# A change to a kernel

A Trainium2 kernel in Tile. Each change is traced through the code before it is run; then its result is given, and at the end why.

## The inputs

From the reference program:

~~~python
D_MODEL = 1024
BATCH = 1
SEQ = 1024
DEPTH = 1
CHUNK = 64
Q_BLOCK = 128
EPS = 1e-6
POOL_WIDTH = D_MODEL // 4
POOL_WINDOWS = (2, 4, 8, 16)
POOL_GROUPS = len(POOL_WINDOWS)
POOL_GROUP = POOL_WIDTH // POOL_GROUPS
GLA_WIDTH = D_MODEL // 4
GLA_HEADS = 4
GLA_HEAD_DIM = GLA_WIDTH // GLA_HEADS
GLA_GATE_RANK = 16
GLA_TAU = 16.0
FOX_WIDTH = D_MODEL - POOL_WIDTH - GLA_WIDTH
FOX_HEAD_DIM = 64
FOX_HEADS = FOX_WIDTH // FOX_HEAD_DIM
D_FF = ((-(-8 * D_MODEL // 3)) + 255) // 256 * 256
IN_SIZES = (POOL_WIDTH,
            GLA_WIDTH, GLA_WIDTH, GLA_WIDTH, GLA_WIDTH,
            GLA_GATE_RANK,
            FOX_WIDTH, FOX_WIDTH, FOX_WIDTH,
            FOX_HEADS)
IN_WIDTH = sum(IN_SIZES)
N_MIXERS = 3
PLE_DIM = 256
MLA_HEADS = 16
MLA_Q_LORA = 384
MLA_KV_LORA = 256
MLA_NOPE = 64
MLA_ROPE = 32
MLA_V = 64
MLA_WIDTH = MLA_HEADS * MLA_V
MLA_IN = MLA_Q_LORA + MLA_KV_LORA + MLA_ROPE + MLA_WIDTH
ROPE_THETA = 10000.0
CONV_WIDTH = 3
CONV_DIM = D_MODEL
def setup_inputs(seed=0):
    out = dict(first_inputs(seed))
    for name, value in second_inputs(seed + 1).items():
        if name != "x":
            out[name + "_2"] = value
    return out
def setup_inputs(seed=0):
    import zlib
    import numpy as np
    out = dict(_drawn_inputs(seed))
    spreads = {}
    factors = {'ln1': 3.611,
     'b_a': 4.171,
     'gla_gn': 8.0,
     'ln2': 4.472,
     'ln_f': 2.897,
     'norm_g_2': 8.0,
     'mla_q_norm_2': 8.0,
     'mla_kv_norm_2': 8.0,
     'p_2': 4.55,
     'ple_proj_2': 4.549,
     'ple_gate_2': 8.0}
    for name, (base, spread) in spreads.items():
        noise = np.random.default_rng([zlib.crc32(name.encode()), seed]).standard_normal(out[name].shape)
        drawn = base * np.exp(spread * noise) if base else spread * noise
        out[name] = __import__('jax').numpy.asarray(drawn.astype(out[name].dtype))
    for name, factor in factors.items():
        out[name] = (out[name] * factor).astype(out[name].dtype)
    return out
~~~

## The kernel

This version passes the check below. Parts that the changes do not touch are left out, as marked.

~~~python
from contextlib import ExitStack
import numpy as np
import concourse.bass as bass
import concourse.tile as tile
from concourse import mybir
from concourse.masks import make_identity
F32 = mybir.dt.float32
F32R = mybir.dt.float32r
I32 = mybir.dt.int32
AF = mybir.ActivationFunctionType
ALU = mybir.AluOpType
AX = mybir.AxisListType
PSUM = bass.MemoryType.PSUM
DRAM = bass.MemoryType.DRAM
P = 128
T = 1024
D = 1024
EPS = 1e-6
NEG = -1.0e30
SCALE = float(np.float32(96 ** -0.5))
def f(ap):
    return ap.bitcast(F32)
class K:
# ... lines 24 to 26 left out
    def pool(self, name, bufs=1, space=None, side=None):
        kw = {}
        if space is not None:
            kw["space"] = space
        else:
            if side:
                kw["side"] = side
        if space is not DRAM:
            kw["reuse_waits"] = "tile"
        return self.tc.tile_pool(name=name, bufs=bufs, **kw)
    def dump(self, name, ap, dst=None):
        if name in self.dbg:
            d = self.dbg[name]
            self.nc.sync.dma_start(d if dst is None else dst(d), ap)
    def split(self, hi, lo, src, scale=None):
        nc = self.nc
        if scale is None:
            nc.scalar.copy(hi, src)
            nc.vector.tensor_tensor(lo, src, f(hi), ALU.subtract)
        else:
            nc.scalar.activation(hi, src, AF.Copy, scale=scale)
            nc.vector.scalar_tensor_tensor(lo, src, scale, f(hi), ALU.mult, ALU.subtract)
    def mm3(self, ps, lh, ll, rh, rl, first, last):
        mm = self.nc.tensor.matmul
        mm(ps, lh, rh, start=first, stop=False)
        mm(ps, lh, rl, start=False, stop=False)
        mm(ps, ll, rh, start=False, stop=last)
# ... lines 54 to 61 left out
    def to_T(self, h, tb, hi, lo, pp, tag="tp"):
# ... lines 63 to 69 left out
    def t16(self):
        return [self.big.tile([P, 8, 512], F32R, tag="t16", name="t16") for _ in range(4)]
    def load_w(self, src, n, pool, hi_tag="whi", lo_tag="wlo", st_tag="wst", bufs=None):
# ... lines 73 to 75 left out
        kw = {} if bufs is None else {"bufs": bufs}
        hi = pool.tile([P, n], F32R, tag=hi_tag, name="whi", **kw)
        lo = pool.tile([P, n], F32R, tag=lo_tag, name="wlo", **kw)
        self.split(hi, lo, st[:, :n])
        return hi, lo
    def run(self):
        with ExitStack() as ctx:
# ... lines 83 to 86 left out
            else:
                self.v_cm.close()
# ... lines 89 to 95 left out
            else:
                self.big_cm.close()
    def consts(self, ctx):
        nc = self.nc
        cp = ctx.enter_context(self.pool("cp"))
        self.cp = cp
        self.dp = ctx.enter_context(self.pool("dp", space=DRAM))
        self.sm = ctx.enter_context(self.pool("sm", bufs=4))
        self.open_big()
        self.stage = ctx.enter_context(self.pool("stage", bufs=2))
# ... lines 106 to 130 left out
    def phase0(self):
        nc, I = self.nc, self.I
        dp = self.dp
        hT = self.t16()
        self.hi, self.lo = [hT[0], hT[2]], [hT[1], hT[3]]
        hi, lo = self.hi, self.lo
# ... lines 137 to 140 left out
        with ExitStack() as ctx:
            wp = ctx.enter_context(self.pool("w0", bufs=2))
            pm = ctx.enter_context(self.pool("pm", bufs=5, space=PSUM))
            pt = ctx.enter_context(self.pool("pt", bufs=3, space=PSUM))
            gp = ctx.enter_context(self.pool("graw"))
            gv = gp.tile([P, 8, 256], F32, tag="gv", name="gv")
            sg = gp.tile([P, 8, 256], F32, tag="sg", name="sg")
# ... lines 148 to 156 stand in the diff
                    st = self.stage.tile([P, 1024], F32, tag="wst", name="wst")[:, :m * n]
                    nc.sync.dma_start(st, I[f"win_m{u}"][:, k0 * n:(k0 + m) * n])
# ... lines 159 to 170 stand in the diff
                xs = []
                def load_x(tb):
                    x = xp.tile([P, 1024], F32, tag="x", name="x", bufs=4)
                    nc.sync.dma_start(x, I["x"][tb * P:(tb + 1) * P, :])
                    xs.append(x)
                load_x(0)
                g1 = self.bcast(xp, "ln1", 1024)
                w0 = unit_w(tw, 0, 272)
                load_x(1)
                for tb in range(8):
# ... lines 181 to 186 left out
                    self.to_T(h, tb, hi, lo, pt)
                    if tb == 1:
                        w1 = unit_w(tw, 1, 264)
                    if tb == 3:
                        self.load_consts()
                for tb in range(8):
                    ps = unit(w0, 272, tb)
                    nc.scalar.copy(gv[:, tb, :], ps[:, :256])
                    nc.vector.tensor_copy(ex[:, tb, 0:16], ps[:, 256:272])
                    ps = unit(w1, 264, tb)
# ... lines 197 to 201 left out
            def fetch():
                if order:
                    ready.append((order[0], self.load_w(I["win_s"][order.pop(0)], 1024, wp)))
            def proj(blk):
                if not ready:
                    fetch()
                n, w = ready.pop(0)
                assert n == blk
                fetch()
                whi, wlo = [t.rearrange("p (a b) -> p a b", b=P) for t in w]
                for c in range(2):
                    ps = pm.tile([P, 512], F32, tag="mm", name="mm")
                    for kb in range(8):
                        self.mm3(ps, whi[:, kb, :], wlo[:, kb, :], hi[c][:, kb, :], lo[c][:, kb, :],
                                 kb == 0, kb == 7)
                    yield c, ps
            def fox_block(n):
                p, j = n // 2, n % 2
                for c, ps in proj(6 + n):
                    th = wp.tile([P, 512], F32R, tag="fh", name="fh")
                    tl = wp.tile([P, 512], F32R, tag="fl", name="fl")
                    self.split(th, tl, ps, 0.125 if j == 0 else None)
                    nc.sync.dma_start(f(self.qk_s[p][2 * j])[:, c * 512:c * 512 + 512], f(th))
                    nc.sync.dma_start(f(self.qk_s[p][2 * j + 1])[:, c * 512:c * 512 + 512], f(tl))
            with ExitStack() as c2:
                ga = c2.enter_context(self.pool("ga"))
                pl = c2.enter_context(self.pool("pl"))
# ... lines 229 to 233 left out
                for c in range(2):
                    ps = pt.tile([P, 4, P], F32, tag="tp", name="tps")
                    for k in range(4):
                        nc.tensor.transpose(ps[:72, k, :], ex[:, 4 * c + k, :], self.ident)
                    cs = slice(c * 512, c * 512 + 512)
                    nc.vector.tensor_copy(alow[:, cs], ps[0:16].rearrange("p a b -> p (a b)"))
                    nc.scalar.copy(ff[:, cs], ps[64:72].rearrange("p a b -> p (a b)"))
                with self.pool("gl") as gl:
                    G = self.gla_consts(gl, gmask)
                    las = [self.gla_decay(gl, b, w_a_up, pm, alow) for b in range(2)]
                    qk = []
                    for b in range(2):
# ... lines 246 to 251 left out
                        qk.append((q, k))
# ... lines 253 to 255 left out
                    for b in range(2):
# ... lines 257 to 260 left out
                        us.append(u)
# ... lines 262 to 264 left out
                    for n, st in enumerate(steps):
                        if isinstance(st, int):
                            fox_block(st)
                        else:
                            next(st, None)
                        if n in (1, 4):
                            self.pool_mix(pl, wp, pm, n // 4, us[n // 4], wpool)
# ... lines 272 to 287 stand in the diff
        nc.scalar.activation(e, e, AF.Exp, scale=-1.0)
        nc.scalar.activation(e, e, AF.Ln, bias=1.0)
        nc.vector.scalar_tensor_tensor(out, x, 0.0, e, ALU.min, ALU.subtract)
    def fox_gate(self, gl, ff):
# ... lines 292 to 301 left out
        self.split(fh, fl, F)
# ... lines 303 to 313 left out
    def gla_decay(self, gl, b, w_a_up, pm, alow):
# ... lines 315 to 317 left out
        for c in range(2):
            ps = pm.tile([P, 512], F32, tag="mm", name="mm")
# ... lines 320 to 323 left out
    def gla(self, gl, G, b, q, k, la, pt, gv, sg):
# ... lines 325 to 327 left out
        cb = slice(b * P, (b + 1) * P)
# ... lines 329 to 348 left out
        for hh in range(2):
            r = slice(hh * 64, hh * 64 + 64)
            at.append(gl.tile([P, 8, P], F32, tag="ge", name="at", bufs=2))
            nc.gpsimd.memset(at[hh], 0.0)
            for g in range(2):
                pa = pt.tile([P, 4, P], F32, tag="tp", name="pa")
                for j in range(4):
                    ts = slice((g * 4 + j) * P, (g * 4 + j + 1) * P)
                    nc.tensor.matmul(pa[:, j, :], ki[r, ts], qi[r, ts], start=True, stop=True)
# ... lines 358 to 362 left out
            ps = pt.tile([P, 4, P], F32, tag="tp", name="tps")
# ... lines 364 to 368 left out
        S = []
        for t in ("gqi", "gki"):
            S.append(gl.tile([P, 8, P], F32, tag=t, name="gS"))
            nc.gpsimd.memset(S[-1], 0.0)
        for g in range(2):
            pk = [pt.tile([P, 4, P], F32, tag="tp", name="pk") for _ in range(2)]
# ... lines 375 to 389 left out
        mh = gl.tile([P, T], F32R, tag="la", name="mh", bufs=2)
        ml = gl.tile([P, T], F32R, tag="bc", name="ml")
        os = []
        for g in range(2):
            gs = slice(g * 4, g * 4 + 4)
            po = pt.tile([P, 4, P], F32, tag="tp", name="po")
            for j in range(4):
                tb = g * 4 + j
                for hh in range(2):
                    hs = slice(hh * 64, hh * 64 + 64)
                    nc.tensor.matmul(po[:, j, hs], at[hh][:, tb, :], gv[:, tb, b * P + hh * 64:b * P + hh * 64 + 64],
                                     start=(hh == 0), stop=False, skip_group_check=True)
# ... lines 402 to 421 left out
            os.append(o)
        yield
        for g in range(2):
            o = os[g]
            ps = pt.tile([P, 4, P], F32, tag="tp", name="tps")
            for j in range(4):
                nc.tensor.transpose(ps[:, j, :], o[:, j, :], self.ident)
            cs = slice(g * 512, g * 512 + 512)
            self.split(mh[:, cs], ml[:, cs], ps.rearrange("p a b -> p (a b)"))
        nc.scalar.dma_start(f(self.mix_s[2 + b][0]), f(mh))
        nc.scalar.dma_start(f(self.mix_s[2 + b][1]), f(ml))
        yield
    def pool_mix(self, gl, wp, pm, b, u, wpool):
        nc = self.nc
        s = gl.tile([P, 16 + T], F32, tag="ps", name="ps")
        s2 = gl.tile([P, 16 + T], F32, tag="ps2", name="ps2")
        def add(o, a, c, w, r=slice(0, P)):
# ... lines 439 to 441 left out
        lo_, up = slice(0, 64), slice(64, P)
# ... lines 443 to 458 left out
        self.split(wh, wl, wpool[:, b, :])
        for c in range(2):
            cs = slice(c * 512, c * 512 + 512)
            dh = wp.tile([P, 512], F32R, tag="fh", name="pdh")
            dl = wp.tile([P, 512], F32R, tag="fl", name="pdl")
            self.split(dh, dl, u[:, 16 + c * 512:16 + c * 512 + 512])
            ps = pm.tile([P, 512], F32, tag="mm", name="mm")
            self.mm3(ps, wh, wl, dh, dl, True, True)
            mh = wp.tile([P, 512], F32R, tag="fh", name="pmh")
            ml = wp.tile([P, 512], F32R, tag="fl", name="pml")
# ... lines 469 to 475 stand in the diff
            if h < len(heads) and h not in H:
                H[h] = heads[h]()
            return H.get(h)
        def logits(h, u):
            qk, V, og, r0, l, done = head(h)
            S = pp.tile([P, 1024], F32, tag="S", name="S", bufs=2)
            res = []
            for i in u:
                n = (i + 1) * P
                o = 512 * (i % 2) if len(u) == 2 else P if i == 4 else 0
                qk(i, S, o)
# ... lines 487 to 493 stand in the diff
            Pt = ap.tile([P, 1024], F32, tag="P", name="P", bufs=lead + 1)
            for i, (S, m, l) in zip(u, res):
                o = 512 * (i % 2) if len(u) == 2 else 0
                nc.scalar.activation(Pt[:, o:o + (i + 1) * P], S, AF.Exp, bias=m, accum_out=l)
            probs[h, u] = Pt
        def pv_tiles(h, g):
            if (h, g) not in tiles:
                tiles[h, g] = [(ap.tile([P, 8, P], F32R, tag="pth", name="pth", bufs=npt),
                                ap.tile([P, 8, P], F32R, tag="ptl", name="ptl", bufs=npt))
                               for _ in range((2 * g + 5) // 4)]
            return tiles[h, g]
        def turn(h, u):
            g = u[0] // 2
            tt = pv_tiles(h, g)
            Pt = probs.pop((h, u))
            last = 2 * g + 1
            if len(u) == 2:
                blk = [(i, j) for j in range(last + 1) for i in u if j <= i]
            else:
                blk = [(u[0], j) for j in range(u[0] + 1)]
            for b0 in range(0, len(blk), 4):
                bl = blk[b0:b0 + 4]
                ps = pp.tile([P, 4, P], F32, tag="tp", name="tps", bufs=4)
# ... lines 517 to 520 left out
                if len(u) == 2:
                    th, tl = tt[0]
                    self.split(th[:, b0:b0 + w, :], tl[:, b0:b0 + w, :], ps[:, :w, :])
                else:
# ... lines 525 to 527 left out
                    w2 = w - 1 if bl[-1][1] == last else w
                    if w2:
                        v = [t.rearrange("p (a b) c -> p a b c", b=2)[:, :w2, x, :] for t in (th, tl)]
                        self.split(v[0], v[1], ps[:, :w2, :])
                    if w2 < w:
                        self.split(th[:, 2 * w2, :], tl[:, 2 * w2, :], ps[:, w2, :])
        def values(h, g):
            qk, V, og, r0, l, done = H[h]
            t_ = tiles.pop((h, g))
            O = pp.tile([P, 512], F32, tag="tp", name="O", bufs=4)[:, :256]
            last = 2 * g + 1
            for j in range(last + 1):
                c = slice(P, 256) if j == last else slice(0, 256)
                s = slice(2 * (j % 4), 2 * (j % 4) + (1 if j == last else 2))
                v = V(j)
                for k in range(2):
                    nc.tensor.matmul(O[:, c], v, t_[j // 4][k][:, s, :].rearrange("p a b -> p (a b)"),
                                     start=(j == 0 and k == 0), stop=(j == last and k == 1))
            t = ap.tile([64, 256], F32, tag="ot", name="ot", bufs=1)
            nc.scalar.copy(t, O[64:P, :])
            nc.vector.tensor_tensor(og()[r0:r0 + 64, g * 256:(g + 1) * 256], O[0:64, :], t, ALU.add)
            if g == 3 and done is not None:
                done()
        units = [(h, u) for h in range(len(heads)) for u in ((0, 1), (2, 3), (4,), (5,), (6,), (7,))]
# ... lines 552 to 561 stand in the diff
                    values(h, u[-1] // 2)
    def spans(self, n, o):
        e = 512 - o % 512
        return [(0, min(n, e))] + ([(e, n)] if n > e else [])
    def recip_rows(self, ap, pp, l, name):
# ... lines 567 to 569 left out
        ps = pp.tile([P, 4, P], F32, tag="tp", name="tps", bufs=4)
# ... lines 571 to 575 left out
        rb = ap.tile([P, T], F32, tag="rb", name="rb", bufs=1)
        for a in range(2):
            nc.sync.dma_start(rb[a * 64:(a + 1) * 64, :], d[a:a + 1, :].to_broadcast([64, T]))
        return rb
    def recip_psum(self, ap, pp, l):
# ... lines 581 to 583 left out
        rw = ap.tile([P, T], F32, tag="rb", name="rw", bufs=1)
        rv = rw.rearrange("p (i a b) -> p a i b", a=2, b=64)
        for a in range(2):
            nc.vector.tensor_copy(rv[:, a], rl[:, a, :].rearrange("p (a b) -> p a b", b=1).to_broadcast([P, 8, 64]))
        ps = pp.tile([P, 1024], F32, tag="S", name="S", bufs=2)
        for i in range(8):
            nc.tensor.matmul(ps[:, i * P:(i + 1) * P], rw[:, i * P:(i + 1) * P], self.ident, start=True, stop=True)
# ... lines 591 to 599 stand in the diff
                    nc.sync.dma_start(f(self.ml[c])[:, k, :], f(self.mix_s[k][1])[:, c * 512:c * 512 + 512])
        with ExitStack() as ctx:
            ap = ctx.enter_context(self.pool("fa", bufs=2))
            pp = ctx.enter_context(self.pool("fps", space=PSUM))
            pairs = {}
            def head(h):
                p, hh = h // 2, h % 2
                if hh == 0:
                    pairs[p] = (ap.tile([P, T], F32, tag="og", name="og"),
                                self.sm.tile([P, 2, 8], F32, tag="l", name="l", bufs=2))
                og, l = pairs[p]
                qh_s, ql_s, kh_s, kl_s = [f(t) for t in self.qk_s[p]]
                r = slice(hh * 64, hh * 64 + 64)
                Q1 = ap.tile([P, T], F32R, tag="Q1", name="Q1")
                K1 = ap.tile([P, T], F32R, tag="K1", name="K1")
                Q2 = ap.tile([68, T], F32R, tag="Q2", name="Q2")
                K2 = ap.tile([68, T], F32R, tag="K2", name="K2")
                for dst, src in ((Q1[0:64], qh_s[r]), (Q1[64:P], qh_s[r]), (K1[0:64], kh_s[r]),
                                 (K1[64:P], kl_s[r]), (Q2[0:64], ql_s[r]), (K2[0:64], kh_s[r]),
                                 (Q2[64:68], f(self.aq_s)[h]), (K2[64:68], f(self.ak_s)[h])):
                    self.last = nc.sync.dma_start(f(dst), src)
                def qk(i, S, o):
                    n = (i + 1) * P
                    qs = slice(i * P, n)
                    for a, b in self.spans(n, o):
                        diag = b == n
                        nc.tensor.matmul(S[:, o + a:o + b], Q1[:, qs], K1[:, a:b], start=True, stop=False)
                        nc.tensor.matmul(S[:, o + a:o + b], Q2[:, qs], K2[:, a:b], start=False, stop=not diag)
                        if diag:
                            nc.tensor.matmul(S[:, o + i * P:o + n], self.identr, self.cmask, start=False, stop=True)
                def done():
                    if p < 3:
                        rb = self.recip_rows(ap, pp, l, f"frl{p}")
# ... lines 633 to 651 stand in the diff
            self.dump("mixl", f(self.ml[c]).rearrange("p a b -> p (a b)"), lambda d: d[c])
    def norm_T(self, x, g, pool, tb, hi, lo, pp, keep=None):
        nc = self.nc
        h = pool.tile([P, D], F32, tag="h", name="h", bufs=1) if keep is None else keep
        if keep is None:
# ... lines 657 to 660 left out
        if g is None:
# ... lines 662 to 664 left out
        if hi is not None:
            self.to_T(h, tb, hi, lo, pp)
    def token_major(self, pm, lh, ll, wh, wl, tb, sl, ks):
        c, o = tb // 4, (tb % 4) * P
        ps = pm.tile([P, 512], F32, tag="mm", name="mm")
        for k in ks:
            self.mm3(ps, lh[c][:, k, o:o + P], ll[c][:, k, o:o + P], wh[k][:, sl], wl[k][:, sl],
                     k == ks[0], k == ks[-1])
# ... lines 673 to 678 left out
    def fetch(self):
        if self.order:
            w = self.load_w(self.order.pop(0), 1024, self.wg)
            self.ready.append([t.rearrange("p (a b) -> p a b", b=P) for t in w])
    def feature_major(self, w, hi, lo, c):
        ps = self.pm.tile([P, 512], F32, tag="mm", name="mm")
        for kb in range(8):
            self.mm3(ps, w[0][:, kb, :], w[1][:, kb, :], hi[c][:, kb, :], lo[c][:, kb, :], kb == 0, kb == 7)
        return ps
    def by_k(self, tiles, lh, ll, wh, wl):
        pss = [self.pm.tile([P, 512], F32, tag="mm", name="mm") for _ in tiles]
        for k in range(8):
            for ps, (tb, sl) in zip(pss, tiles):
                c, o = tb // 4, (tb % 4) * P
                self.mm3(ps, lh[c][:, k, o:o + P], ll[c][:, k, o:o + P], wh[k][:, sl], wl[k][:, sl],
                         k == 0, k == 7)
        return pss
    def proj_o(self):
        nc, I = self.nc, self.I
        self.xz_cm = ExitStack()
        self.xp = self.xz_cm.enter_context(self.pool("x1"))
        x1 = self.x1 = self.xz()
        self.mm_cm = ExitStack()
        pm = self.pm = self.mm_cm.enter_context(self.pool("pm2", bufs=6, space=PSUM))
        pt = self.pt = self.mm_cm.enter_context(self.pool("pt2", bufs=2, space=PSUM))
        self.wg_cm = ExitStack()
        self.wg = self.wg_cm.enter_context(self.pool("wg", bufs=2, side="right"))
# ... lines 706 to 709 left out
        mh, ml = self.mh, self.ml
        halves = [slice(0, 512), slice(512, 1024)]
        with ExitStack() as ctx:
            wp = ctx.enter_context(self.pool("wo"))
            slots = [[wp.tile([P, D], F32R, tag=f"w{n}{j}", name=f"wo{n}{j}") for j in range(2)] for n in range(8)]
            w = [slots[n] for n in (7, 6, 0, 1, 2, 3, 4, 5)]
            for k in range(8):
                st = self.stage.tile([P, 1024], F32, tag="wst", name="wst")
                nc.sync.dma_start(st, I["w_o"][k])
                self.split(w[k][0], w[k][1], st)
# ... lines 720 to 727 left out
            def out(tb):
                for sl in halves:
                    add(tb, sl, self.token_major(pm, mh, ml, wh, wl, tb, sl, range(8)))
# ... lines 731 to 734 left out
            def turn(*tbs):
                for tb in tbs:
                    if tb % 4 == 0:
                        h2h.append(self.big.tile([P, 8, 512], F32R, tag="t16", name="t16"))
                        h2l.append(self.big.tile([P, 8, 512], F32R, tag="t16", name="t16"))
                    self.to_T(h.pop(tb), tb, h2h, h2l, pt)
            first = [(tb, sl) for tb in range(3) for sl in halves]
# ... lines 742 to 776 left out
    def mlp(self):
        nc, I, pm = self.nc, self.I, self.pm
        x1 = self.x1
        hi, lo = self.h2
        groups = [range(0, 2)] + [range(n, n + 4) for n in range(2, 22, 4)]
        with ExitStack() as ctx:
            wd = ctx.enter_context(self.pool("wd", bufs=4))
            ap = ctx.enter_context(self.pool("aT", bufs=4))
            tp = ctx.enter_context(self.pool("mt", bufs=3))
            hp = ctx.enter_context(self.pool("hp", bufs=1))
            for gi, fs in enumerate(groups):
                ah, al, dh, dl = {}, {}, {}, {}
                last = gi == len(groups) - 1
                for fb in fs:
# ... lines 791 to 796 left out
                    def up(c, ps):
                        cs = slice(c * 512, c * 512 + 512)
# ... lines 799 to 814 left out
                if last and self.upto > 3:
# ... lines 816 to 821 left out
                    hs = {}
# ... lines 823 to 839 left out
                for tb in range(8):
                    ts = slice(tb * P, tb * P + P)
                    for e in range(2):
                        sl = slice(e * 512, e * 512 + 512)
                        ps = pm.tile([P, 512], F32, tag="mm", name="mm")
# ... lines 845 to 864 left out
    def rope_tables(self):
# ... lines 866 to 874 left out
        V = nc.vector
# ... lines 876 to 907 left out
    def latent(self, pm, tag_kw, w, k0, n, c):
        ps = pm.tile([P, 512], F32, **{"tag": "mm", "name": "mm", **tag_kw})
        cs = slice(c * 512, c * 512 + 512)
        for k in range(n):
            ks = slice(k * P, k * P + P)
            self.mm3(ps, w[0][:, ks], w[1][:, ks], self.cqh[:, k0 + k, cs], self.cql[:, k0 + k, cs],
                     k == 0, k == n - 1)
        return ps
    def mla(self):
        nc, I, pm, pt = self.nc, self.I, self.pm, self.pt
        hi, lo = self.h3
# ... lines 919 to 921 left out
        cqh = self.cqh = cq.tile([P, 5, T], F32R, tag="cqh", name="cqh")
        cql = self.cql = cq.tile([P, 5, T], F32R, tag="cql", name="cql")
# ... lines 924 to 930 left out
        def unit_w(pool, name, n):
            w = [pool.tile([P, 8, n], F32R, tag=t, name=t) for t in (name + "h", name + "l")]
            step = 1024 // n
            for k0 in range(0, 8, step):
                m = min(step, 8 - k0)
                st = self.stage.tile([P, 1024], F32, tag="wst", name="wst")[:, :m * n]
                sv = st.rearrange("p (a b) -> p a b", b=n)
                nc.sync.dma_start(sv, I[name][:, k0:k0 + m, :])
                self.split(w[0][:, k0:k0 + m, :], w[1][:, k0:k0 + m, :], sv)
            return w
        def unit(w, n, tb):
            c, o = tb // 4, (tb % 4) * P
            ps = pm.tile([P, 512], F32, tag="mm", name="mm")
            for kb in range(8):
                self.mm3(ps[:, :n], hi[c][:, kb, o:o + P], lo[c][:, kb, o:o + P],
                         w[0][:, kb, :], w[1][:, kb, :], kb == 0, kb == 7)
            return ps
        def turn(u, tb, k0, n):
            ts = slice(tb * P, tb * P + P)
            ps = pt.tile([P, 4, P], F32, tag="tp", name="tps")
            for k in range(n):
                nc.tensor.transpose(ps[:, k, :], u[:, k * P:(k + 1) * P], self.ident)
            self.split(cqh[:, k0:k0 + n, ts], cql[:, k0:k0 + n, ts], ps[:, :n, :])
        def latents(um, w, n, d, g, k0, keep=None):
            late = None
            for tb in range(8):
                ps = unit(w, n, tb)
# ... lines 958 to 960 left out
                if keep is not None:
                    nc.vector.tensor_copy(keep[:, tb, :], ps[:, d:n])
                if late is not None:
                    turn(*late)
                late = u, tb, k0, d // P
            turn(*late)
        rot_cm = ExitStack()
        rot = rot_cm.enter_context(self.pool("rot"))
        ct, st = [rot.tile([P, T], F32, tag=t, name=t) for t in ("ct", "st")]
        with self.pool("um0", bufs=3) as um, self.pool("uw0") as up:
            gq = um.tile([P, 384], F32, tag="gq", name="gq", bufs=1)
            w = self.ready.pop(0), self.ready.pop(0)
            for p in range(2):
                gate(p, w[p], 0)
            w0 = unit_w(up, "mla_u0", 384)
# ... lines 976 to 985 left out
        rot_cm.close()
        ctx = self.ctx3 = ExitStack()
        fp = ctx.enter_context(self.pool("lf", bufs=1))
        weights = {}
        def weight(p):
            weights[p] = (self.load_w(I["w_q_n"][p], 384, fp, "wqh", "wql"),
                          self.load_w(I["w_k"][p], 256, fp, "wkh", "wkl"))
        tq = [fp.tile([P, T], F32R, tag=t, name=t) for t in ("tqh", "tql", "tkh", "tkl")]
        with ExitStack() as c2:
            up = c2.enter_context(self.pool("uw1"))
            w1 = unit_w(up, "mla_u1", 288)
            gates(4)
            gates(5)
            weight(0)
            gates(6)
            gates(7)
            self.wg_cm.close()
            um = c2.enter_context(self.pool("um1", bufs=3))
# ... lines 1004 to 1006 left out
            nc.sync.dma_start(gk, I["kv_norm"].to_broadcast([P, 256]))
            latents(um, w1, 288, 256, gk, 3, kr)
        self.big_cm.close()
        kp = ctx.enter_context(self.pool("kp"))
# ... lines 1011 to 1039 stand in the diff
        x1, x2 = kr[:, :, 0:16], kr[:, :, 16:32]
        ct, st_ = self.ck
        for o_, a, b, op in ((kx[:, :, 0:16], ct, st_, ALU.subtract), (kx[:, :, 16:32], st_, ct, ALU.add)):
# ... lines 1043 to 1050 stand in the diff
                nc.tensor.transpose(ps[:32, k, :], kx[:, c * 4 + k, :], self.ident)
            cs = slice(c * 512, c * 512 + 512)
            pv = ps[:32].rearrange("p a b -> p (a b)")
            for i in range(2):
                self.split(Kh[i][64:96, cs], Kl[i][64:96, cs], pv)
        km = self.stage.tile([P, 1024], F32, tag="wst", name="km")[:8, :]
# ... lines 1057 to 1082 stand in the diff
                    pair(p)
                tt, Vt, l, ogs = pairs[p]
                Qh = ap.tile([104, T], F32R, tag="Qh", name="Qh")
                Ql = ap.tile([96, T], F32R, tag="Ql", name="Ql")
                nc.sync.dma_start(f(Qh)[64:104, :], f(self.qr_s)[0, h])
                nc.sync.dma_start(f(Ql)[64:96, :], f(self.qr_s)[1, h, 0:32])
# ... lines 1089 to 1097 stand in the diff
                    return ogs[0]
                def qk(i, S, o):
                    n = (i + 1) * P
                    qs = slice(i * P, n)
                    for a, b in self.spans(n, o):
                        mm, So = nc.tensor.matmul, S[:, o + a:o + b]
                        mm(So, Qh[:, qs], kh[:, a:b], start=True, stop=False)
                        mm(So, Qh[:96, qs], kl[:, a:b], start=False, stop=False)
                        mm(So, Ql[:, qs], kh[:96, a:b], start=False, stop=True)
                def done():
                    if p < 7:
                        rb = self.recip_rows(ap, pp, l, f"mrl{p}")
                        nc.gpsimd.tensor_tensor(og(), og(), rb, ALU.mult)
                        nc.gpsimd.tensor_tensor(self.zs[p], self.zs[p], og(), ALU.mult)
                    else:
                        rb = self.recip_psum(ap, pp, l)
                        for c in range(2):
                            cs = slice(c * 512, c * 512 + 512)
# ... lines 1116 to 1122 stand in the diff
            w = [self.load_w(I["w_q_r"][2 * g + j], 384, rp, f"wq{j}h", f"wq{j}l", bufs=1) for j in range(2)]
            for c in range(2):
                cs = slice(c * 512, c * 512 + 512)
                a1, b1, a2, b2 = [rp.tile([P, 512], F32, tag=n, name=n, bufs=1) for n in ("a1", "b1", "a2", "b2")]
                between(2 * g + c)
                ps = self.latent(self.pm, {}, w[0], 0, 3, c)
                nc.vector.tensor_tensor(a1, ps, ct[:, cs], ALU.mult)
                nc.vector.tensor_tensor(b1, ps, st[:, cs], ALU.mult)
                ps = self.latent(self.pm, {}, w[1], 0, 3, c)
                nc.vector.tensor_tensor(a2, ps, st[:, cs], ALU.mult)
                nc.vector.tensor_tensor(b2, ps, ct[:, cs], ALU.mult)
                nc.gpsimd.tensor_tensor(a1, a1, a2, ALU.subtract)
                nc.gpsimd.tensor_tensor(b1, b1, b2, ALU.add)
                for r0, x in ((0, a1), (16, b1)):
                    th = rp.tile([P, 512], F32R, tag="rh", name="rh")
                    tl = rp.tile([P, 512], F32R, tag="rl", name="rl")
                    self.split(th, tl, x)
                    for j, y in ((0, th), (1, tl)):
                        nc.scalar.dma_start(f(self.qr_s)[j, g * 8:g * 8 + 8, r0:r0 + 16, cs], f(y))
    def tail(self):
        nc, I, zs = self.nc, self.I, self.zs
        self.ctx3.close()
        self.cq_cm.close()
        self.open_big()
        halves = [slice(0, 512), slice(512, 1024)]
        with ExitStack() as ctx:
            tp = ctx.enter_context(self.pool("tl"))
            wp = ctx.enter_context(self.pool("w4"))
            pm = self.pm = ctx.enter_context(self.pool("pm4", bufs=6, space=PSUM))
            pt = ctx.enter_context(self.pool("pt4", bufs=2, space=PSUM))
            def weights(name):
                w = []
                for k, n in enumerate((3, 4, 5, 0, 1, 2, 6, 7)):
                    w.append(self.load_w(I[name][k], D, wp, f"w{n}h", f"w{n}l"))
                return [a[0] for a in w], [a[1] for a in w]
            def t4(n):
                return tp.tile([P, D], F32, tag=("t2h", "t2l", "t3h")[n], name=f"t{n}")
            self.ple_s = self.dp.tile([8, P, D], F32, tag="ples", name="ples")
            pT = [self.load_w(I["pT"][k], D, tp, f"t{2 + k}h", f"t{2 + k}l") for k in range(2)]
            o = self.t16()
            oh, ol = [o[0], o[2]], [o[1], o[3]]
            for e, sl in enumerate(halves):
                pw = [self.load_w(I["ple_proj"][k][:, sl], 512, tp, f"t{k}h", f"t{k}l") for k in range(2)]
                for tb in range(8):
                    ts = slice(tb * P, tb * P + P)
                    ps = pm.tile([P, 512], F32, tag="mm", name="mm")
                    for k in range(2):
                        self.mm3(ps, pT[k][0][:, ts], pT[k][1][:, ts], pw[k][0], pw[k][1], k == 0, k == 1)
                    t = tp.tile([P, 512], F32, tag="po", name="po", bufs=4)
# ... lines 1172 to 1176 left out
            wh, wl = weights("w_out")
            for c in range(2):
                for p in range(8):
                    self.split(oh[c][:, p, :], ol[c][:, p, :], zs[p][:, c * 512:c * 512 + 512])
# ... lines 1181 to 1183 left out
            h, hh, hl = {}, [], []
# ... lines 1185 to 1191 left out
            def turn(*tbs):
                for tb in tbs:
                    if tb % 4 == 0:
                        hh.append(self.big.tile([P, 8, 512], F32R, tag="t16", name="t16"))
                        hl.append(self.big.tile([P, 8, 512], F32R, tag="t16", name="t16"))
# ... lines 1197 to 1214 left out
            else:
# ... lines 1216 to 1228 left out
                def last(tb):
# ... lines 1230 to 1259 left out
def blocks(w, cols):
    kb = w.shape[0] // P
# ... lines 1262 to 1334 left out
def kernel(**inputs):
# ... lines 1336 to 1339 left out
    for name, a in prep(inputs).items():
        arrays[f"in_{name}_dram"] = a
        I[name] = nc.dram_tensor(f"in_{name}_dram", a.shape, mybir.dt.from_np(a.dtype), kind="ExternalInput").ap()
# ... lines 1343 to 1347 left out
~~~

## The check

Each version is built for the chip and then run in the instruction-level simulator with its race detector on. The run must end, and the outputs must be finite and agree with the reference within bounds. A version can fail by a data race, a semaphore race, a deadlock, NaN or inf, wrong values, a read of memory that it has not written, or a refusal by the build. The simulator fills memory that was never written with NaN and refuses most reads of bytes that still belong to an earlier tile. Tile gives a tile its slot at its first write; tiles of one tag take their slots in the order in which the code first writes them, while other ready work may be reordered; a deadlock over slots is found when the kernel is built.

## Change 1, to the kernel above

~~~diff
--- before.py
+++ after.py
@@ -148,9 +148,9 @@
             ff = gp.tile([8, T], F32, tag="ff", name="ff")
             ex = gp.tile([P, 8, 72], F32, tag="ex", name="ex")
             nc.gpsimd.memset(ex, 0.0)
-            def unit_w(tw, u, n):
-                whi = tw.tile([P, 8, 272], F32R, tag="twh", name="twh")
-                wlo = tw.tile([P, 8, 272], F32R, tag="twl", name="twl")
+            def unit_w(tw, u, n, w=272):
+                whi = tw.tile([P, 8, w], F32R, tag="twh", name="twh")
+                wlo = tw.tile([P, 8, w], F32R, tag="twl", name="twl")
                 step = 1024 // n
                 for k0 in range(0, 8, step):
                     m = min(step, 8 - k0)
@@ -159,12 +159,7 @@
                     self.split(whi[:, k0:k0 + m, :n], wlo[:, k0:k0 + m, :n], st.rearrange("p (a b) -> p a b", b=n))
                 return whi, wlo
             def unit(w, n, tb):
-                c, o = tb // 4, (tb % 4) * P
-                ps = pm.tile([P, 512], F32, tag="mm", name="mm")
-                for kb in range(8):
-                    self.mm3(ps[:, :n], hi[c][:, kb, o:o + P], lo[c][:, kb, o:o + P],
-                             w[0][:, kb, :n], w[1][:, kb, :n], kb == 0, kb == 7)
-                return ps
+                return self.in_unit(pm, "mm", 5, w, n, tb)
             with ExitStack() as c2:
                 xp = c2.enter_context(self.pool("xp", bufs=2))
                 tw = c2.enter_context(self.pool("tw", bufs=2))
@@ -272,16 +267,26 @@
             self.v_cm = ExitStack()
             vp = self.v_cm.enter_context(self.pool("fv", side="right"))
             self.V = vp.tile([P, 8, 8, P], F32R, tag="V", name="V")
-            with self.pool("tw2", bufs=2) as tw:
-                for u in range(2):
-                    w = unit_w(tw, 2 + u, 256)
-                    for tb in range(8):
-                        ps = unit(w, 256, tb)
-                        pv = ps[:, :256].rearrange("p (a b) -> p a b", b=64)
-                        self.split(self.V[:, tb, 4 * u:4 * u + 4, 0:64], self.V[:, tb, 4 * u:4 * u + 4, 64:128], pv)
+            self.vw_cm = ExitStack()
+            vw = self.vw_cm.enter_context(self.pool("vw", side="right"))
+            with self.pool("tw2") as tw:
+                w = unit_w(tw, 2, 256, 256)
+                self.vw = unit_w(vw, 3, 256, 256)
+                for tb in range(8):
+                    self.fox_v(0, tb, unit(w, 256, tb))
                 with self.pool("fg") as fg:
                     self.fox_gate(fg, ff)
-        self.dump("V", f(self.V).rearrange("p a b c -> p (a b c)"))
+    def in_unit(self, pp, tag, bufs, w, n, tb):
+        c, o = tb // 4, (tb % 4) * P
+        ps = pp.tile([P, 512], F32, tag=tag, name="mm", bufs=bufs)
+        for kb in range(8):
+            self.mm3(ps[:, :n], self.hi[c][:, kb, o:o + P], self.lo[c][:, kb, o:o + P],
+                     w[0][:, kb, :n], w[1][:, kb, :n], kb == 0, kb == 7)
+        return ps
+    def fox_v(self, u, tb, ps):
+        pv = ps[:, :256].rearrange("p (a b) -> p a b", b=64)
+        hs = slice(4 * u, 4 * u + 4)
+        self.split(self.V[:, tb, hs, 0:64], self.V[:, tb, hs, 64:128], pv)
     def log_sigmoid(self, x, e, out):
         nc = self.nc
         nc.scalar.activation(e, x, AF.Abs)
@@ -469,7 +474,7 @@
             self.split(mh, ml, ps, self.pool_scale[:, b:b + 1])
             nc.scalar.dma_start(f(self.mix_s[b][0])[:, cs], f(mh))
             nc.scalar.dma_start(f(self.mix_s[b][1])[:, cs], f(ml))
-    def attend(self, ap, pp, heads, npt, lead=2, vlag=1, ntp=2):
+    def attend(self, ap, pp, heads, npt, fill=None, lead=2, vlag=1):
         nc = self.nc
         H, tiles, probs = {}, {}, {}
         def head(h):
@@ -487,7 +492,7 @@
                 m = self.sm.tile([P, 1], F32, tag="m", name="m", bufs=8)
                 nc.vector.tensor_reduce(m, S[:, o:o + n], axis=AX.X, op=ALU.max, negate=True)
                 res.append((S[:, o:o + n], m, l[:, i:i + 1]))
-            if u[-1] == 4:
+            if u[-1] == 6:
                 head(h + 1)
             return res
         def expo(h, u, res):
@@ -552,10 +557,11 @@
         for n in range(len(units) + lead + vlag):
             if n < len(units):
                 e = logits(*units[n])
+                if fill is not None:
+                    fill(n // 6, n % 6)
+                expo(*units[n], e)
             if 0 <= n - lead < len(units):
                 turn(*units[n - lead])
-            if n < len(units):
-                expo(*units[n], e)
             if 0 <= n - lead - vlag < len(units):
                 h, u = units[n - lead - vlag]
                 if u[-1] % 2:
@@ -591,9 +597,10 @@
         return ps
     def fox(self):
         nc = self.nc
-        mx = self.t16()
-        self.mh, self.ml = [mx[0], mx[2]], [mx[1], mx[3]]
+        late = []
         def mixes():
+            mx = self.t16()
+            self.mh, self.ml = [mx[0], mx[2]], [mx[1], mx[3]]
             for k in range(4):
                 for c in range(2):
                     nc.sync.dma_start(f(self.mh[c])[:, k, :], f(self.mix_s[k][0])[:, c * 512:c * 512 + 512])
@@ -633,19 +640,29 @@
                         nc.gpsimd.tensor_tensor(og, og, rb, ALU.mult)
                     else:
                         rb = self.recip_psum(ap, pp, l)
-                    for c in range(2):
-                        if p == 3:
+                    def out():
+                        for c in range(2):
                             cs = slice(c * 512, c * 512 + 512)
-                            nc.vector.tensor_tensor(og[:, cs], og[:, cs], rb[:, cs], ALU.mult)
-                        self.split(self.mh[c][:, 4 + p, :], self.ml[c][:, 4 + p, :], og[:, c * 512:c * 512 + 512])
+                            if p == 3:
+                                nc.vector.tensor_tensor(og[:, cs], og[:, cs], rb[:, cs], ALU.mult)
+                            self.split(self.mh[c][:, 4 + p, :], self.ml[c][:, 4 + p, :], og[:, cs])
+                    if p < 2:
+                        late.append(out)
+                    else:
+                        out()
                 return qk, (lambda j: self.V[:, j, h, :]), (lambda: og), hh * 64, l[:, hh, :], done if hh else None
-            def first(h):
-                r = head(h)
-                if h == 1:
+            def fill(h, k):
+                n = 6 * h + k
+                if n < 24 and n % 3 == 1:
+                    tb = n // 3
+                    self.fox_v(1, tb, self.in_unit(pp, "tp", 4, self.vw, 256, tb))
+                if n == 24:
                     with self.tc.issue_after(self.last.ins):
                         mixes()
-                return r
-            self.attend(ap, pp, [(lambda h=h: first(h)) for h in range(8)], 3)
+                    for o in late:
+                        o()
+            self.attend(ap, pp, [(lambda h=h: head(h)) for h in range(8)], 3, fill)
+        self.vw_cm.close()
         self.v_cm.close()
         for c in range(2):
             self.dump("mixh", f(self.mh[c]).rearrange("p a b -> p (a b)"), lambda d: d[c])
@@ -1011,29 +1028,26 @@
         Kh = [kp.tile([104, T], F32R, tag=f"Kh{i}", name=f"Kh{i}") for i in range(2)]
         Kl = [kp.tile([96, T], F32R, tag=f"Kl{i}", name=f"Kl{i}") for i in range(2)]
         ap = ctx.enter_context(self.pool("la", bufs=2))
-        def project(p, q, pm, kw):
-            for c in range(2):
-                cs = slice(c * 512, c * 512 + 512)
-                if q:
-                    self.split(tq[0][:, cs], tq[1][:, cs], self.latent(pm, kw, weights[p][0], 0, 3, c), SCALE)
-                else:
-                    self.split(tq[2][:, cs], tq[3][:, cs], self.latent(pm, kw, weights[p][1], 3, 2, c))
+        def project(p, q, c, pm, kw):
+            cs = slice(c * 512, c * 512 + 512)
+            if q:
+                self.split(tq[0][:, cs], tq[1][:, cs], self.latent(pm, kw, weights[p][0], 0, 3, c), SCALE)
+            else:
+                self.split(tq[2][:, cs], tq[3][:, cs], self.latent(pm, kw, weights[p][1], 3, 2, c))
         def load_v(p):
             return self.load_w(I["w_v"][p // 2], 512, ap, "wvh", "wvl", bufs=1)
-        def values(p, w, pm, kw):
-            vh, vl = w
-            Vt = [ap.tile([P, 8, 2, P], F32R, tag="Vt", name="Vt", bufs=3) for _ in range(2)]
-            for tb in range(8):
-                ts = slice(tb * P, tb * P + P)
-                ps = pm.tile([P, 512], F32, **{"tag": "mm", "name": "mm", **kw})
-                for k in range(2):
-                    ks = slice(k * 256, k * 256 + 256)
-                    self.mm3(ps[:, :256], cqh[:, 3 + k, ts], cql[:, 3 + k, ts], vh[:, ks], vl[:, ks],
-                             k == 0, k == 1)
-                pv = ps[:, :256].rearrange("p (a b) -> p a b", b=64)
-                for a in range(2):
-                    self.split(Vt[a][:, tb, :, 0:64], Vt[a][:, tb, :, 64:P], pv[:, 2 * a:2 * a + 2, :])
-            return Vt
+        def value_tiles():
+            return [ap.tile([P, 8, 2, P], F32R, tag="Vt", name="Vt", bufs=3) for _ in range(2)]
+        def values(Vt, tb, w, pm, kw):
+            ts = slice(tb * P, tb * P + P)
+            ps = pm.tile([P, 512], F32, **{"tag": "mm", "name": "mm", **kw})
+            for k in range(2):
+                ks = slice(k * 256, k * 256 + 256)
+                self.mm3(ps[:, :256], cqh[:, 3 + k, ts], cql[:, 3 + k, ts], w[0][:, ks], w[1][:, ks],
+                         k == 0, k == 1)
+            pv = ps[:, :256].rearrange("p (a b) -> p a b", b=64)
+            for a in range(2):
+                self.split(Vt[a][:, tb, :, 0:64], Vt[a][:, tb, :, 64:P], pv[:, 2 * a:2 * a + 2, :])
         wv = load_v(0)
         kx = kst[:, 256:512].rearrange("p (a b) -> p a b", b=32)
         ky = kst[:, 512:640].rearrange("p (a b) -> p a b", b=16)
@@ -1043,8 +1057,8 @@
             nc.gpsimd.tensor_tensor(o_, x1, a, ALU.mult)
             nc.gpsimd.tensor_tensor(ky, x2, b, ALU.mult)
             nc.gpsimd.tensor_tensor(o_, o_, ky, op)
-        project(0, True, pm, {})
-        project(0, False, pm, {})
+        for n in range(4):
+            project(0, n < 2, n % 2, pm, {})
         for c in range(2):
             ps = pt.tile([P, 4, P], F32, tag="tp", name="tps")
             for k in range(4):
@@ -1057,26 +1071,32 @@
         nc.sync.dma_start(km, I["kmask"])
         for i in range(2):
             nc.scalar.copy(Kh[i][96:104, :], km)
-        Vt0 = values(0, wv, pm, {})
+        Vt0 = value_tiles()
+        for tb in range(8):
+            values(Vt0, tb, wv, pm, {})
         self.mm_cm.close()
         with ExitStack() as c2:
             pp = c2.enter_context(self.pool("lps", space=PSUM))
             pairs, one = {}, {"tag": "tp", "bufs": 4}
             def pair(p):
-                if p > 0:
-                    project(p, True, pp, one)
-                    project(p, False, pp, one)
-                    if p % 2 == 0:
-                        pairs["V"] = values(p, pairs.pop("wv"), pp, one)
-                else:
+                if p == 0:
                     pairs["V"] = Vt0
+                elif p % 2 == 0:
+                    pairs["V"] = pairs["next"]
                 l = self.sm.tile([P, 2, 8], F32, tag="l", name="l", bufs=2)
                 pairs[p] = tq, pairs["V"][p % 2], l, []
-            def ahead(p):
-                if p < 8:
-                    weight(p)
-                    if p % 2 == 0:
-                        pairs["wv"] = load_v(p)
+            def fill(h, k):
+                p = h // 2 + 1
+                if p > 7:
+                    return
+                if h % 2 and k < 4:
+                    project(p, k // 2 == 0, k % 2, pp, one)
+                if p % 2 == 0:
+                    n = h % 2 * 6 + k
+                    if n == 3:
+                        pairs["next"] = value_tiles()
+                    for tb in {3: (0, 1), 4: (2,), 5: (3,), 10: (4, 5), 11: (6, 7)}.get(n, ()):
+                        values(pairs["next"], tb, pairs["wv"], pp, one)
             def head(h):
                 p, hh = h // 2, h % 2
                 if hh == 0:
@@ -1089,9 +1109,11 @@
                 kh, kl = Kh[hh], Kl[hh]
                 for dst, src in zip((Qh, Ql, kh, kl), tt):
                     last = nc.sync.dma_start(f(dst)[0:64, :], f(src)[hh * 64:hh * 64 + 64, :])
-                if hh == 1:
-                    with self.tc.issue_after(last.ins):
-                        ahead(p + 1)
+                with self.tc.issue_after(last.ins):
+                    if hh == 1 and p < 7:
+                        weight(p + 1)
+                    if hh == 0 and p % 2 and p < 7:
+                        pairs["wv"] = load_v(p + 1)
                 def og():
                     if not ogs:
                         ogs.append(ap.tile([P, T], F32, tag="og", name="og"))
@@ -1116,7 +1138,7 @@
                             nc.gpsimd.tensor_tensor(self.zs[p][:, cs], self.zs[p][:, cs], og()[:, cs], ALU.mult)
                             nc.vector.tensor_tensor(self.zs[p][:, cs], self.zs[p][:, cs], rb[:, cs], ALU.mult)
                 return qk, (lambda j: Vt[:, j, hh, :]), og, hh * 64, l[:, hh, :], done if hh else None
-            self.attend(ap, pp, [(lambda h=h: head(h)) for h in range(16)], 2)
+            self.attend(ap, pp, [(lambda h=h: head(h)) for h in range(16)], 2, fill)
     def rope_q(self, rp, ct, st, between):
         nc, I = self.nc, self.I
         for g in range(2):
~~~

### Trace

1. The hunks in order.
 - `unit_w` gains a width `w` for tags twh/twl. `unit` now calls `in_unit` (PSUM tag and pool as arguments, reading `self.hi`/`self.lo`).
 - Phase 0 tail: pool `vw` (right side) holds unit 3's weights. `tw2` has one buffer. `fox_v(0, …)` fills only V heads 0-3 there, and the V dump goes.
 - `attend`: signature with `fill`. The next head is built at unit 6 instead of 4. `fill` and `expo` now come before `turn`.
 - `fox`: `mixes` allocates the t16 tiles late. `late` defers the splits into `mh`/`ml`. `fill` runs unit 3 and, at n = 24, `mixes` and the deferred splits.
 - `mla`: `project` and `values` are cut into pieces driven by `fill`. `weight` and `load_v` are called from `head`.

2. `unit_w` and `in_unit`. Units 0 and 1 call with the default 272, so `[:, :, :n]` stays in bounds. Units 2 and 3 have n = w = 256, step 4, k0 = 0 and 4, m·n = 1024, which fits the stage tile. In phase 0 the tag is "mm" with `bufs=5`, equal to the pool's 5. In fox the tag is "tp" with 4, matching the other tp tiles. `self.hi, self.lo` are set at the top of phase 0. Nothing is wrong here.

3. Space. In phase 0, the old tw2 held 2·2·8·272·4 = 34816 bytes; tw2 plus vw now hold 4·8·256·4 = 32768, a fall. In fox, vw adds 16384 bytes. Per partition, in KiB: V 32, vw 16, stage 8, and pool fa with og 8, Q1/K1 16, Q2/K2 16, P 12, pth/ptl 24, ot 1, rb 4, which is 81. If the big pool is four t16 tiles (64), the sum is 201, against about 208 usable by the Trainium skill's SBUF page. The bytes of `cp`, `sm` and the big pool's bufs are in lines left out, so the total cannot be formed. The risk remains open.

4. The `attend` order. Trip n: logits(n), fill, expo(n), turn(n-2), values(n-3). `P` has lead + 1 = 3 slots. At n = 3, expo writes the fourth Pt, which reuses Pt 0's slot; its reader turn(0) was emitted at n = 2. On trip n, Pt n-2, n-1 and n are live: three, so no slot cycle. S has two slots and expo(n) is emitted before logits(n+1). The fill between logits and expo uses only "tp", and each tp tile is drained by its split before another is needed in quantity. PSUM is S 2·2 banks plus tp 4 banks = 8. That order holds.

5. Is the next head built in time? Unit 4 of head h, `(6,)`, calls `head(h+1)`, and unit 6(h+1) uses it. In mla, head h+1 overwrites `Kh[hh]`, whose last readers are the qk calls of head h-1, emitted earlier. Closed.

6. The V fill in fox: `n < 24 and n % 3 == 1` gives n = 1, 4, …, 22 and tb = 0…7. Heads 4-7 of V are first read by `values(4, 0)`, at unit 25 (u = (2,3) gives g = 1; u = (0,1) is unit 24, ending in 1, gives g = 0), so at n = 24 + 3 = 27. All eight tb are written by n = 22. `hi`/`lo` are last read at n = 22, and `mixes` takes t16 tiles at n = 24. Closed.

7. The deferred splits. `done` runs from `values(h, 3)`, which is reached for unit 6h + 5 at n = 6h + 5 + lead + vlag = 6h + 8. For pair p, `done` belongs to head 2p + 1:
 - p = 0: head 1, n = 14;
 - p = 1: head 3, n = 26;
 - p = 2: head 5, n = 38;
 - p = 3: head 7, n = 50, and the loop runs to len(units) + 2 = 50.
 `fill` is called with `(n // 6, n % 6)`, so its inner n equals the loop's n, and `if n == 24:` runs once. Does `late` hold both outs then? At n = 24 it holds only p = 0's. Two trips later, p = 1's `done` meets `if p < 2: late.append(out)` and appends to a list that nothing iterates again.

8. Check of that count. The call is `self.attend(ap, pp, [...], 3, fill)`, so `lead=2, vlag=1` apply. Units per head are (0,1), (2,3), (4,), (5,), (6,), (7,): six. Head 3's last unit is 23, its `turn` comes at n = 25 and its `values` at n = 26. Had the flush come at n = 26, it would still precede `values` in that trip. No later line of `fox` touches `late`: after `attend` come only `vw_cm.close()`, `v_cm.close()` and the dumps. The suspicion stands.

9. What is missing? `out` for p = 1 is the only writer of `mh[c][:, 5, :]` and `ml[c][:, 5, :]` for c = 0 and 1. `mixes` writes k = 0…3, p = 0 writes 4, p = 2 writes 6, p = 3 writes 7. So block 5, 512 columns of four bytes in each of four tiles, has no writer. `proj_o` takes `mh, ml = self.mh, self.ml` and calls `token_major(pm, mh, ml, wh, wl, tb, sl, range(8))`, whose k = 5 reads `lh[c][:, 5, o:o + P]` as a matmul operand. Those bytes are new in tag t16, the tag that held phase 0's `hT`. They are therefore either the old tile's bytes or never written. No schedule supplies the missing write.

10. Is `og` of p = 0 safe until its flush? og has two slots: p = 0 and p = 1. The third og is first written by `values(4, 0)` at n = 27, after the flush at 24. Closed, and no slot deadlock arises. For p = 2 and 3, `self.mh` exists from n = 24.

11. mla, `project`. `fill(h, k)` with h odd and k = 0…3 writes tq for pair p+1; `head(2p+1)`, the last reader of the old tq, was emitted at h = 2p, k = 4. `head(2p+2)` copies tq at h = 2p+1, k = 4, after the k = 3 piece. `weight(p+1)` is called in `head(2p+1)`, before its use and after the projections of pair p. Closed.

12. mla, `values`. At h = 2, k = 3 (loop n = 15) `pairs["next"]` is made. Vt has 3 slots: Vt0[0], Vt0[1], next[0], and next[1] needs Vt0[0]'s slot, whose last reader `values(1, 3)` is at n = 14. For p = 4, tile 1 at n = 39 needs next[0]'s slot of heads 4 and 5, read last at n = 38. `head(4)` binds `pairs["next"]` at n = 22, and the tb 4-7 fills end at n = 23, before `values(4, 0)` at n = 27. `load_v(2)` comes in head 2 (h = 1, k = 4), before n = 15. Closed.

13. Weighing. The unsummed SBUF total in step 3 could refuse the build before any run, but the printed lines do not show it overflowing. The lost split in steps 7 to 9 is certain on every schedule: block 5 of `mh`/`ml` is read by `proj_o` without a write. As the t16 slots belonged to earlier tiles, the expected first report is the refused read.

Verdict before the run: it reads memory that it has not written, or goes out of bounds (chance of passing: 3 in 100).

### Result

The version read memory that it had not written, or went out of bounds.

~~~text
RuntimeError: Attempt to read data for sbuf tensor t16_3667 (id: 399) accessed memory that's potentially conflicting with
  - t16_78 (line 71, 
~~~

## Trying a fix

Steps 7 to 9 found this. The message's `t16_3667` is a late `mh`/`ml` tile, its unwritten block 5 still belonging to `t16_78` of line 71; the message is cut there. A repair must run pair 1's `out` after `mixes`; trip 26 already does, so only pair 0 needs deferring.

~~~diff
--- before.py
+++ after.py
@@ -647,5 +647,5 @@
                                 nc.vector.tensor_tensor(og[:, cs], og[:, cs], rb[:, cs], ALU.mult)
                             self.split(self.mh[c][:, 4 + p, :], self.ml[c][:, 4 + p, :], og[:, cs])
-                    if p < 2:
+                    if p < 1:
                         late.append(out)
                     else:
~~~

Pair 0 finishes at trip 14 and is flushed at 24; pair 1 finishes at 26, when `self.mh` exists, and its split runs at once, as for pairs 2 and 3. All eight blocks then have writers. No tile is added, and `og` of pair 1 is read before its slot is reused. What remains is a second fault in the reordered `mla`, which the first run may not have reached; the slot and order counts there came out closed. Chance of passing: 87 in 100.

The patched version passed the check.

The pass confirms the cause: pair 1's split in trip 26 supplies block 5. It cures the fault and adds no order. It gives up only the deferral of pair 1, which was never needed. The flush could instead move to trip 27, before that trip's `values` writes the third `og`. The run does not test the hunks of `mla` alone, and the patched version was not run on a chip.

## Why change 1 failed

The rule comes from the check: most reads of bytes that still belong to an earlier tile are refused, a matmul operand's here among them, so every block that `proj_o` reads needs a write in the new tile. The passing kernel took the t16 tiles at the top of `fox` and split directly in `done` for every pair. A chip would be harmed too (not run): the code multiplies leftover bytes in place of the pair's output.

The trace in hindsight. Step 7 decided it, by setting trips 14, 26, 38 and 50 against the single flush at 24; step 9 followed the loss to `proj_o`. One slip stands in step 6, "at unit 25": `values(4, 0)` belongs to unit 24, as the same sentence then says, and its trip 27 is right. Recounting bears out the other numbers: eight V fills by trip 22, the Vt slots freed at 14 and 38, 81 KiB for the printed tiles of pool fa. Step 3 left the space total open because lines are left out; the failing run got past the build, which settles it. Step 9 left open whether the bytes were an earlier tile's or never written; step 13 took the earlier owner as the likelier, and the message agrees. The patched version, changed in that one condition, passed, so no second fault was hidden behind the first in this check.

To carry over. When a change defers work into a list flushed once at a fixed loop trip, compute the trip of every append, pipeline lag included, and check that each comes before the flush.
